# A change to a kernel

A Trainium2 kernel in Tile. Each change is traced through the code before it is run; then its result is given, and at the end why.

## The inputs

From the reference program:

~~~python
D_MODEL = 1024
BATCH = 1
SEQ = 512
DEPTH = 2
ATT_HEADS = 8
ATT_HEAD_DIM = 64
ATT_WIDTH = ATT_HEADS * ATT_HEAD_DIM
IDX_HEADS = 4
IDX_DIM = 64
TOPK_MAX = 256
Q_BLOCK = 128
M_HEADS = 4
M_HEAD_DIM = 128
M_WIDTH = M_HEADS * M_HEAD_DIM
CHUNK = 128
CONV_K = 4
D_FF = 2816
ROPE_THETA = 10000.0
EPS = 1e-6
IN_SIZES = (ATT_WIDTH, ATT_HEAD_DIM, ATT_HEAD_DIM, IDX_HEADS * IDX_DIM, IDX_DIM, IDX_HEADS, 2 * M_WIDTH, M_WIDTH, M_WIDTH, M_HEADS, M_HEADS)
IN_COLS = ATT_WIDTH + 2 * ATT_HEAD_DIM + IDX_HEADS * IDX_DIM + IDX_DIM + IDX_HEADS + 4 * M_WIDTH + 2 * M_HEADS
kernel_name = "hybrid_dsa_mlstm_macaron"
_drawn_inputs = setup_inputs
def setup_inputs(seed: int = 0) -> dict:
    key = jax.random.key(seed)
    keys = jax.random.split(key, 19)
    def nrm(k, shape, scale):
        return scale * jax.random.normal(k, shape, jnp.float32)
    mix_w = ATT_WIDTH + M_WIDTH
    return {
        "x": nrm(keys[0], (BATCH, SEQ, D_MODEL), 1.0),
        "ffn1_norm": 1.0 + nrm(keys[1], (DEPTH, D_MODEL), 0.02),
        "ffn1_w_gate": nrm(keys[2], (DEPTH, D_MODEL, D_FF), D_MODEL ** -0.5),
        "ffn1_w_up": nrm(keys[3], (DEPTH, D_MODEL, D_FF), D_MODEL ** -0.5),
        "ffn1_w_down": nrm(keys[4], (DEPTH, D_FF, D_MODEL), D_FF ** -0.5),
        "mix_norm": 1.0 + nrm(keys[5], (DEPTH, D_MODEL), 0.02),
        "w_in": nrm(keys[6], (DEPTH, D_MODEL, IN_COLS), D_MODEL ** -0.5),
        "conv_w": nrm(keys[7], (DEPTH, CONV_K, 1, 2 * M_WIDTH), CONV_K ** -0.5),
        "conv_b": nrm(keys[8], (DEPTH, 2 * M_WIDTH), 0.02),
        "gate_b": jnp.concatenate([nrm(keys[9], (DEPTH, M_HEADS), 0.1),
                                   3.0 + nrm(keys[10], (DEPTH, M_HEADS), 0.5)], axis=-1),
        "q_norm": 1.0 + nrm(keys[11], (DEPTH, ATT_HEAD_DIM), 0.02),
        "k_norm": 1.0 + nrm(keys[12], (DEPTH, ATT_HEAD_DIM), 0.02),
        "m_norm": 1.0 + nrm(keys[13], (DEPTH, M_HEADS, M_HEAD_DIM), 0.02),
        "w_out": nrm(keys[14], (DEPTH, mix_w, D_MODEL), mix_w ** -0.5),
        "ffn2_norm": 1.0 + nrm(keys[15], (DEPTH, D_MODEL), 0.02),
        "ffn2_w_gate": nrm(keys[16], (DEPTH, D_MODEL, D_FF), D_MODEL ** -0.5),
        "ffn2_w_up": nrm(keys[17], (DEPTH, D_MODEL, D_FF), D_MODEL ** -0.5),
        "ffn2_w_down": nrm(keys[18], (DEPTH, D_FF, D_MODEL), D_FF ** -0.5),
    }
def setup_inputs(seed=0):
    import zlib
    import numpy as np
    out = dict(_drawn_inputs(seed))
    spreads = {}
    factors = {'ffn1_norm': 3.039,
     'conv_b': 5.069,
     'q_norm': 8.0,
     'k_norm': 8.0,
     'm_norm': 4.462,
     'ffn2_norm': 4.321}
    for name, (base, spread) in spreads.items():
        noise = np.random.default_rng([zlib.crc32(name.encode()), seed]).standard_normal(out[name].shape)
        drawn = base * np.exp(spread * noise) if base else spread * noise
        out[name] = jnp.asarray(drawn.astype(out[name].dtype))
    for name, factor in factors.items():
        out[name] = (out[name] * factor).astype(out[name].dtype)
    return out
~~~

## The kernel

This version passes the check below. Parts that the changes do not touch are left out, as marked.

~~~python
import numpy as np
import concourse.bass as bass
import concourse.bacc as _bacc
import concourse.tile as tile
from concourse import bass_utils, mybir
F32 = mybir.dt.float32
F32R = mybir.dt.float32r
I32 = mybir.dt.int32
AF = mybir.ActivationFunctionType
ALU = mybir.AluOpType
AX = mybir.AxisListType
PSUM = bass.MemoryType.PSUM
P = 128
S = 512
D = 1024
DEPTH = 2
DFF = 2816
NKT = D // P
NB = S // P
FB = 256
NFB = DFF // FB
AH, AD = 8, 64
IH = 4
MH, MD = 4, 128
TOPK = 128
EPS = 1e-6
BIG = 1e30
FILL = -3.3e38
MARK = -3.4e38
UN = 1024
LAG = {"norm": 12, "prep": 3, "prep2": 4, "f0": 1, "q0": 12, "qprep": 5, "att": 2, "ml": 2, "hm": 9,
       "gates": 16, "ffn": 6, "ffn0": 8, "bc": 4, "g": 5, "fl": 1, "sc": 1, "attend": 3, "np": 1}
HEADS = (("o", 0), ("qk", 0), ("qk", 1), ("qk", 2), ("o", 1), ("qk", 3), ("o", 2), ("o", 3))
PLAIN = ((0, 0), (0, 1), (1, 0), (1, 1))
H = S // 2
WARM = 16
RAWS = 6
PRODUCTS = (("a11", "b11", 0, True), ("s2", "t2", 1, True), ("a12", "b21", 0, False), ("s1", "t1", 2, True),
            ("s3", "t3", 1, False), ("a22", "t4", 3, True), ("s4", "b22", 2, False))
DOWNS = {(1, 1): (), (5, 0): ((3, 0), (5, 1)), (5, 1): ((7, 2), (7, 3))}
START = (0, 4, 7)
POOLC = (0, 0)
PACE = {1: 2, 2: 1, 3: 1}
ORDER = (0, 1, 2, 3)
POOLU = tuple(range(4, 32))
GROUPS = [(0,)] + [(b, b + 1) for b in range(1, NFB, 2)]
BUFS = {"tmp": 4, "lg": 3, "pT": 2, "wi": 1, "wt": 1}
C_KI = 256
C_K = 320
C_W = 384
C_G = 388
C_V = 396
C_A = 460
class Trunk:
    def __init__(self, tc, t):
        self.tc = tc
        self.nc = tc.nc
        self.t = t
    def run(self):
        tc = self.tc
        with tc.tile_pool(name="const", bufs=1) as self.cp, \
             tc.tile_pool(name="wts", bufs=3) as self.wp, \
             tc.tile_pool(name="act", bufs=1) as self.ap_, \
             tc.tile_pool(name="tmp", bufs=4) as self.tp, \
             tc.tile_pool(name="sml", bufs=2) as self.sp, \
             tc.tile_pool(name="psm", bufs=4, space=PSUM) as self.pm, \
             tc.tile_pool(name="psa", bufs=3, space=PSUM) as self.pa:
            self.threads = []
            self.setup()
            with tc.manual_schedule(engines={mybir.EngineType.PE}):
                for l in range(DEPTH):
                    self.norm(self.g1[l], LAG["ffn"] if l else LAG["ffn0"])
                    self.ffn()
                    self.mixer(l)
                    self.norm(self.g2[l], LAG["ffn"])
                    self.ffn()
            for i in range(NKT):
                self.nc.sync.dma_start(self.t["out"][i], self.x[i])
    def spawn(self, gen, wait=0):
        self.threads.append([gen, wait])
    def tick(self):
        for th in list(self.threads):
            th[1] -= 1
            if th[1] <= 0:
                w = next(th[0], None)
                if w is None:
                    self.threads.remove(th)
                else:
                    th[1] = w
    def drain(self):
        while self.threads:
            self.tick()
    def join(self, flag):
        while not flag():
            self.tick()
    def setup(self):
        nc, cp, t = self.nc, self.cp, self.t
        self.x = []
        self.stream = []
        self.jobs = []
        self.last = []
        self.plan = self.ffn_plan()
        for l in range(DEPTH):
            self.ffn_units(l, "1")
            n0 = len(self.jobs)
            for u in range(4):
                self.add(t["w_a"][l, u], 2 * C_A)
# ... lines 108 to 110 left out
            for nm, h in HEADS:
                if nm == "o":
                    self.add(t["w_o"][l, h])
                else:
                    for i in range(2):
                        self.add(t["w_qk"][l, 2 * h + i])
            for u in range(8):
                self.add(t["w_out"][l, u])
            for i in POOLU:
                self.jobs[n0 + i] = self.jobs[n0 + i][:2] + (True,)
            self.ffn_units(l, "2")
        self.made = 0
# ... lines 123 to 126 left out
        for l in range(DEPTH):
            g = cp.tile([P, NKT], F32, name=f"g1_{l}", tag=f"g1_{l}")
            nc.scalar.dma_start(g, t["g1"][l])
            self.g1.append(g)
        for tag, shape, n in ([(f"y{c}{i}", [P, S], 1) for i in range(NKT) for c in "hl"] +
                              [("zah", [P, 4, S], 1), ("zal", [P, 4, S], 1), ("kT", [P, 4, S], 1),
                               ("qT", [P, AH, S], 1), ("s4a", [P, S], 4), ("s4b", [P, UN], 2)]):
            for _ in range(n):
                self.ap_.tile(shape, F32R, name=tag, tag=tag, bufs=n)
        warm = cp.tile([P, 1], F32, name="warm", tag="warm")
        nc.vector.memset(warm, 0.0)
        nc.scalar.activation(warm, warm, AF.Silu)
        self.ones = cp.tile([P, P], F32, name="ones", tag="ones")
        nc.gpsimd.memset(self.ones, 1.0)
        with self.tc.manual_schedule(engines={mybir.EngineType.PE}):
            ps = self.pa.tile([P, S], F32, name="aux", tag="aux")
            for _ in range(WARM):
                self.mm(ps[:, 0:P], self.ones, self.ones, True, True)
        with self.tc.high_priority(offset=20000):
            for i in range(NKT):
                xt = cp.tile([P, S], F32, name=f"x{i}", tag=f"x{i}")
                nc.sync.dma_start(xt, t["x"][i])
                self.x.append(xt)
                if i in START:
                    self.fetch()
        def const(nm, shape, src):
            c = cp.tile(shape, F32, name=nm, tag=nm)
            nc.sync.dma_start(c, src)
            return c
        self.zid = cp.tile([P, 3 * P], F32R, name="zid", tag="zid")
        z = self.tmp()[:, 0:3 * P]
        nc.sync.dma_start(z, t["ident"])
        nc.scalar.activation(self.zid, z, AF.Copy)
        z = self.zid.bitcast(F32)
        self.ident = z[:, P:2 * P]
        self.pick = cp.tile([32 + MH, MH], F32R, name="pick", tag="pick")
# ... lines 163 to 170 left out
    def ffn_plan(self):
        plan = [("U", 0, i) for i in range(4)]
        plan += [("U", 1, 0), ("U", 1, 1), ("D", 0, 0), ("D", 0, 1), ("U", 1, 2), ("U", 1, 3)]
        for gi in range(1, len(GROUPS)):
            for i, b in enumerate(GROUPS[gi]):
                if b == 1:
                    continue
                at = DOWNS.get((gi, i), ((3, 0), (5, 1)) if i == 0 else ((2, 2), (5, 3)))
                for p in range(7):
                    plan += [("D", gi - 1, u) for n, u in at if n == p]
                    plan.append(("Q", b, p))
                plan += [("D", gi - 1, u) for n, u in at if n == 7]
        return plan + [("D", len(GROUPS) - 1, u) for u in range(4)]
    def add(self, src, n=UN, dma=False):
        self.jobs.append((self.plain, (self.raw(src, n), n), dma))
    def raw(self, src, n=UN):
        self.stream.append((src, n))
        self.last.append(len(self.jobs))
        return len(self.stream) - 1
    def ffn_units(self, l, n):
        t = self.t
        for kind, b, i in self.plan:
            if kind == "U":
                m, u = PLAIN[i]
                self.add(t["w" + "gu"[m] + n][l, b, u], dma=b == 1 and (l > 0 or n == "2" or u == 1))
            elif kind == "D":
                self.add(t["wda" + n][l, i] if b == 0 else t["wdb" + n][l, b - 1, i], dma=b == 0)
            else:
                if i == 0:
                    q = {}
                form = PRODUCTS[i][0]
                new = {"a11": ("a11",), "s2": ("a21", "a22"), "a12": ("a12",)}.get(form, ())
                for nm in new:
                    q[nm] = self.raw(t["w" + "gu"[nm[1] == "2"] + n][l, b, int(nm[2]) - 1])
                for nm in {"s2": ("a11",), "s3": ("a11", "a21"), "a22": ("a22",), "s4": ("a12",)}.get(form, ()):
                    self.last[q[nm]] = len(self.jobs)
                self.jobs.append((self.form, (form, q), False))
    def fetch(self):
        src, n = self.stream[len(self.raws)]
        raw = self.wp.tile([P, UN], F32, name="raw", tag="raw", bufs=RAWS)
        self.nc.sync.dma_start(raw[:, :n], src)
        self.raws.append(raw)
    def got(self, i):
        while len(self.raws) <= i:
            self.fetch()
        return self.raws[i]
    def plain(self, i, n):
        return self.got(i)[:, :n]
    def form(self, nm, q):
        add, sub = ALU.add, ALU.subtract
        def comb(x, y, op, out=None):
            if out is None:
                out = self.ap_.tile([P, UN], F32, name="ws", tag="s4b", bufs=2)
            self.tc.keep_in_program_order(self.nc.gpsimd.tensor_tensor(out=out, in0=x, in1=y, op=op))
            return out
        if nm[0] == "a":
            return self.got(q[nm])
        if nm == "s2":
            q["s1"] = comb(self.got(q["a21"]), self.got(q["a22"]), add)
            q["s2"] = comb(q["s1"], self.got(q["a11"]), sub)
        elif nm == "s3":
            q["s3"] = comb(self.got(q["a11"]), self.got(q["a21"]), sub)
        elif nm == "s4":
            q["s4"] = comb(self.got(q["a12"]), q["s2"], sub, q["s2"])
        return q[nm]
    def unit(self, ahead=2):
        nc = self.nc
        while self.made < min(self.taken + 1 + ahead, len(self.jobs)):
            fn, args, pool = self.jobs[self.made]
            raw = fn(*args)
            n = raw.shape[-1]
            with self.tc.high_priority(offset=1000):
                hi = self.wp.tile([P, UN], F32R, name="whi", tag="whi")
                lo = self.wp.tile([P, UN], F32R, name="wlo", tag="wlo")
                nc.scalar.activation(hi[:, :n], raw, AF.Copy)
                if pool:
                    nc.scalar.activation(lo[:, :n], hi[:, :n].bitcast(F32), AF.Copy, scale=-1.0)
                    nc.gpsimd.dma_start(lo[:, :n], self.stream[args[0]][0], accum_op=ALU.add)
                else:
                    nc.vector.tensor_tensor(out=lo[:, :n], in0=raw, in1=hi[:, :n].bitcast(F32), op=ALU.subtract)
            self.made += 1
            self.loaded.append((hi, lo))
            while len(self.raws) < len(self.stream) and self.last[len(self.raws) - RAWS] < self.made:
                self.fetch()
        r = self.loaded[self.taken]
        self.loaded[self.taken] = None
        self.taken += 1
        return r
    def tmp(self, tag="tmp"):
        return self.tp.tile([P, S], F32, name=tag, tag=tag, bufs=BUFS[tag])
    def small(self, shape, nm):
        return self.sp.tile(shape, F32, name=nm, tag=nm)
    def mm(self, ps, lhsT, rhs, start, stop):
        self.nc.tensor.matmul(ps, lhsT, rhs, start=start, stop=stop)
    def mm3(self, ps, a, b, start, stop):
        self.mm(ps, a[0], b[0], start, False)
        self.mm(ps, a[0], b[1], False, False)
        self.mm(ps, a[1], b[0], False, stop)
    def rsqrt(self, ms, shape, out=None):
        nc = self.nc
        r = out if out is not None else self.small(shape, "rq_r")
        t = self.sp.tile(shape, I32, name="rq_t", tag="rq_t")
        e = self.small(shape, "rq_e")
        nc.vector.tensor_scalar(t, ms.bitcast(I32), 1, None, op0=ALU.logical_shift_right)
        nc.vector.tensor_scalar(r.bitcast(I32), t, -1, 0x5F3759DF, op0=ALU.mult, op1=ALU.add)
        for _ in range(3):
            nc.vector.scalar_tensor_tensor(e, r, -0.5, r, op0=ALU.mult, op1=ALU.mult)
            nc.vector.tensor_tensor(out=e, in0=e, in1=ms, op=ALU.mult)
            nc.vector.scalar_tensor_tensor(r, e, 1.5, r, op0=ALU.add, op1=ALU.mult)
        return r
    def norm(self, g, ffn=0):
# ... lines 282 to 284 left out
        if ffn:
            ya = [self.ap_.tile([P, 4, S], F32R, name=t, tag=t) for t in ("kT", "big")]
            yb = self.ap_.tile([P, 2, 4, S], F32R, name="qT", tag="qT")
        for i in range(NKT):
            if ffn:
                hi, lo = (ya[0][:, i, :], ya[1][:, i, :]) if i < 4 else (yb[:, 0, i - 4, :], yb[:, 1, i - 4, :])
            else:
                hi = self.ap_.tile([P, S], F32R, name=f"yh{i}", tag=f"yh{i}")
                lo = self.ap_.tile([P, S], F32R, name=f"yl{i}", tag=f"yl{i}")
# ... lines 294 to 302 left out
        self.rsb = self.ap_.tile([P, S], F32, name="rsb", tag="rsb")
# ... lines 304 to 306 left out
    def scale(self, acc):
        nc = self.nc
        ss = self.pa.tile([P, S], F32, name="aux", tag="aux")
# ... lines 310 to 318 left out
        bc = self.pa.tile([P, S], F32, name="aux", tag="aux")
        self.mm(bc, self.ones, dg, True, True)
        nc.scalar.activation(self.rsb, bc, AF.Copy)
        self.normed = True
        if self.gain is not None:
            self.rest = self.combine()
            next(self.rest)
    def combine(self):
        nc = self.nc
        self.yt = {}
        ys = [self.ap_.tile([P, 2, S], F32, name="ys", tag=t, bufs=n)
              for t, n in (("so", 2), ("so", 2), ("stk", 1), ("sc", 1))]
        def part(kh, sh):
            return [ys[2 * kh + p][:, :, sh * H:(sh + 1) * H] for p in range(2)]
        def scale(kh):
            for k in range(4 * kh, 4 * kh + 4):
                nc.vector.scalar_tensor_tensor(ys[k // 2][:, k % 2, :], self.x[k], self.gain[:, k:k + 1], self.rsb,
                                               op0=ALU.mult, op1=ALU.mult)
        def piece(pool, tag, bufs):
            return pool.tile([P, 2, H], F32, name="yc", tag=tag, bufs=bufs)
        def comb(out, x, y, eng):
            for p in range(2):
                eng.tensor_tensor(out=out[p], in0=x[p], in1=y[p], op=ALU.subtract)
        def op(tag, bufs=None):
            return self.ap_.tile([P, 2, H], F32R, name=tag, tag=tag, bufs=bufs)
        def split(nm, src, homes):
            self.yt[nm] = []
            for p in range(2):
                hi, lo = homes[2 * p:2 * p + 2]
                nc.scalar.activation(hi, src[p], AF.Copy)
                nc.vector.tensor_tensor(out=lo, in0=src[p], in1=hi.bitcast(F32), op=ALU.subtract)
                self.yt[nm].append((hi, lo))
        b11, b12, b21, b22 = [part(i, j) for i in range(2) for j in range(2)]
        t1 = [piece(self.tp, t, BUFS[t]) for t in ("wi", "wt")]
        t2 = [piece(self.ap_, "cv", 2) for _ in range(2)]
        scale(0)
        split("b11", b11, [op(t) for t in ("yh0", "yl0", "yh1", "yl1")])
        scale(1)
        comb(t1, b12, b11, nc.vector)
        comb(t2, b22, t1, nc.vector)
        split("t2", t2, [op(t) for t in ("yh2", "yl2", "yh3", "yl3")])
        split("b21", b21, [op(t) for t in ("yh4", "yl4", "yh5", "yl5")])
        comb(b12, b22, b12, nc.vector)
        comb(t2, t2, b21, nc.vector)
        split("t1", t1, [op(t) for t in ("yh6", "yl6", "yh7", "yl7")])
        yield
        split("t3", b12, [op("s4a", 4) for _ in range(4)])
        late = self.ap_.tile([P, 8, 2, H], F32R, name="qT", tag="qT")
        split("t4", t2, [late[:, i] for i in range(4)])
        split("b22", b22, [late[:, i] for i in range(4, 8)])
        yield
    def ffn(self):
        h = {}
        quad = None
        for kind, b, i in self.plan:
            gi = b if kind == "D" else (b + 1) // 2
            if kind != "D" and gi not in h:
                nf = 2 * len(GROUPS[gi])
                tags = ("zah", "zal") if gi % 2 else ("kT", "big")
                h[gi] = None
            if kind == "U":
                if i == 0:
                    ps = [[self.pm.tile([P, S], F32, name="mm", tag="mm") for _ in range(2)] for _ in range(2)]
                self.up_plain(ps, i)
                if i == 3:
                    if b == 0:
                        h[gi] = [self.ap_.tile([P, 2, S], F32R, name="h0", tag="s4b", bufs=2) for _ in range(2)]
                        with self.tc.high_priority(offset=500):
                            self.gate_plain(ps, h[gi])
                    else:
                        h[gi] = [self.ap_.tile([P, nf, S], F32R, name=t, tag=t) for t in tags]
                        next(self.rest)
                        with self.tc.high_priority(offset=500):
                            self.gate_plain(ps, h[gi])
            elif kind == "D":
                self.ffn_down(h[gi], 2 * len(GROUPS[gi]), i)
            else:
                if i == 0:
                    if h[gi] is None:
                        h[gi] = [self.ap_.tile([P, nf, S], F32R, name=t, tag=t) for t in tags]
                    quad = {}
                self.quad(quad, i, h[gi], 2 * (b - GROUPS[gi][0]))
    def up_plain(self, ps, i):
        m, u = PLAIN[i]
        hi, lo = self.unit()
        for k in range(4):
            for f in range(2):
                c = k * FB + f * P
                self.mm3(ps[m][f], (hi[:, c:c + P], lo[:, c:c + P]), self.y[u * 4 + k],
                         u == 0 and k == 0, u == 1 and k == 3)
            self.tick()
    def gate_plain(self, ps, h):
        nc = self.nc
        self.join(lambda: self.normed)
        gs = [self.tmp("lg") for _ in range(2)]
        for f in range(2):
            nc.vector.tensor_tensor(out=gs[f], in0=ps[0][f], in1=self.rsb, op=ALU.mult)
        for f in range(2):
            g = gs[f]
            nc.scalar.activation(g, g, AF.Silu)
            nc.vector.tensor_tensor(out=g, in0=g, in1=self.rsb, op=ALU.mult)
            t = self.tmp("pT")
            nc.vector.tensor_tensor(out=t, in0=ps[1][f], in1=g, op=ALU.mult)
            hi = h[0][:, f, :]
            nc.scalar.activation(hi, t, AF.Copy)
            nc.vector.tensor_tensor(out=h[1][:, f, :], in0=t, in1=hi.bitcast(F32), op=ALU.subtract)
    def quad(self, q, i, h, j):
        nc = self.nc
        nm, tn, bank, first = PRODUCTS[i]
        hi, lo = self.unit()
        if first:
            q[bank] = self.pm.tile([P, 2, H], F32, name="mm", tag="mm")
        ps = q[bank]
        for f in range(2):
            for k in range(4):
                c = slice(k * FB + f * P, k * FB + (f + 1) * P)
                y = self.yt[tn][k // 2]
                y = (y[0][:, k % 2, :], y[1][:, k % 2, :])
                for n, (a, r) in enumerate(((hi, y[0]), (hi, y[1]), (lo, y[0]))):
                    nc.tensor.matmul(ps[:, f, :], a[:, c], r, start=first and f == 0 and k == 0 and n == 0,
                                     stop=k == 3 and n == 2, skip_group_check=True)
            self.tick()
        def tile(tag):
            return self.tmp(tag).rearrange("p (f s) -> p f s", f=2)
        def put(g, u, sh):
            c = slice(sh * H, (sh + 1) * H)
            nc.vector.tensor_tensor(out=u, in0=u, in1=g, op=ALU.mult)
            nc.scalar.activation(h[0][:, j:j + 2, c], u, AF.Copy)
            nc.vector.tensor_tensor(out=h[1][:, j:j + 2, c], in0=u, in1=h[0][:, j:j + 2, c].bitcast(F32),
                                    op=ALU.subtract)
        with self.tc.high_priority(offset=300):
            self.assemble(q, nm, ps, tile, put)
    def assemble(self, q, nm, ps, tile, put):
        nc = self.nc
        if nm == "a11":
            q["q"] = tile("pT")
            nc.scalar.activation(q["q"], ps, AF.Copy)
        elif nm == "s2":
            q["u2"] = tile("lg")
            nc.vector.tensor_tensor(out=q["u2"], in0=ps, in1=q["q"], op=ALU.add)
        elif nm == "a12":
            q["g0"] = tile("pT")
            nc.scalar.activation(q["g0"], ps, AF.Silu)
        elif nm == "s3":
            q["u3"] = tile("lg")
            nc.vector.tensor_tensor(out=q["u3"], in0=ps, in1=q["q"], op=ALU.add)
            q["c22"] = tile("lg")
            nc.vector.tensor_tensor(out=q["c22"], in0=q[2], in1=q["u3"], op=ALU.add)
        elif nm == "a22":
            c21 = tile("tmp")
            nc.vector.tensor_tensor(out=c21, in0=q["u3"], in1=ps, op=ALU.subtract)
            put(q["g0"], c21, 0)
        elif nm == "s4":
            c12 = tile("tmp")
            nc.vector.tensor_tensor(out=c12, in0=ps, in1=q["u2"], op=ALU.add)
            nc.scalar.activation(c12, c12, AF.Silu)
            put(c12, q["c22"], 1)
    def ffn_down(self, h, nf, u):
        nc = self.nc
        w = UN // nf
        hi, lo = self.unit()
        for j in range(w // P):
            d = u * (w // P) + j
            ps = self.pa.tile([P, S], F32, name="aux", tag="aux")
            for f in range(nf):
                c = slice(f * w + j * P, f * w + (j + 1) * P)
                self.mm3(ps, (hi[:, c], lo[:, c]), (h[0][:, f, :], h[1][:, f, :]), f == 0, f == nf - 1)
                if f % 2:
                    self.tick()
            with self.tc.high_priority(offset=500):
                nc.vector.scalar_tensor_tensor(self.x[d], ps, 0.5, self.x[d], op0=ALU.mult, op1=ALU.add)
    def mixer(self, l):
        self.norm(self.gm[l])
        self.flips = 0
        self.fronted = False
        self.chosen = {0}
        self.conv = {}
# ... lines 496 to 504 left out
        self.join(lambda: self.fronted)
        self.so = {}
        for nm, h in HEADS:
            if nm == "o":
                self.proj_o(h)
            else:
                self.proj_qk(l, h, 0)
                self.proj_qk(l, h, 1)
# ... lines 513 to 517 left out
    def proj_tok(self, n):
        ps = [self.pm.tile([P, S], F32, name="mm", tag="mm") for _ in range(NB)]
        for u in range(4):
            hi, lo = self.unit()
            for b in range(NB):
                c = slice(b * P, (b + 1) * P)
                for k in range(2):
                    y = self.y[u * 2 + k]
                    w = slice(k * n, (k + 1) * n)
                    self.mm3(ps[b][:, :n], (y[0][:, c], y[1][:, c]), (hi[:, w], lo[:, w]),
                             u == 0 and k == 0, u == 3 and k == 1)
                self.tick()
        return ps
    def tables(self, row, c0, nm):
        nc = self.nc
        g = row[:, c0:c0 + AD].unsqueeze(1).to_broadcast([P, NB, AD])
        if nm == "ktab":
            t = self.tmp("wt").rearrange("p (b d) -> p b d", b=NB)
        else:
            t = self.ap_.tile([P, NB, 2 * AD], F32, name=nm, tag="hn")
# ... lines 538 to 547 left out
        return t
    def rotate(self, out, x, tab, n, tmp, eng):
        nc = self.nc
        def bc(a, m):
            return a.unsqueeze(1).to_broadcast([P, n, m])
        nc.vector.tensor_tensor(out=tmp, in0=x, in1=bc(tab[:, 0:AD], AD), op=ALU.mult)
        eng.tensor_tensor(out=out[:, :, 0:32], in0=x[:, :, 32:64], in1=bc(tab[:, AD:AD + 32], 32), op=ALU.mult)
        eng.tensor_tensor(out=out[:, :, 32:64], in0=x[:, :, 0:32], in1=bc(tab[:, AD + 32:2 * AD], 32),
                                op=ALU.mult)
        nc.vector.tensor_tensor(out=out, in0=out, in1=tmp, op=ALU.add)
    def proj_a(self, l):
        nc = self.nc
        row = self.ap_.tile([P, 136], F32, name="row", tag="row")
# ... lines 561 to 563 left out
        ps = self.proj_tok(C_A)
        a = self.ap_.tile([P, NB, C_V], F32, name="pa", tag="big")
        self.v = self.ap_.tile([P, NB, AD], F32, name="v", tag="v")
# ... lines 567 to 576 left out
        self.w = self.ap_.tile([P, NB, IH], F32, name="widx", tag="widx")
        nc.vector.tensor_scalar(self.w, a[:, :, C_W:C_W + IH], IH ** -0.5 * AD ** -0.5, None, op0=ALU.mult)
        self.gp = self.ap_.tile([P, NB, 2 * MH], F32, name="gp", tag="gp")
        nc.vector.tensor_tensor(out=self.gp, in0=a[:, :, C_G:C_G + 8],
                                in1=row[:, 128:136].unsqueeze(1).to_broadcast([P, NB, 8]), op=ALU.add)
        self.qiT = self.ap_.tile([P, IH, S], F32R, name="qiT", tag="zah")
        self.kT = self.ap_.tile([P, 4, S], F32R, name="kT", tag="kT")
        self.spawn(self.front(a, rk, ktab))
        self.spawn(self.gates(), LAG["gates"])
    def front(self, a, rk, ktab):
        nc = self.nc
        sts = []
        def prep(b):
# ... lines 590 to 599 left out
            pair = self.ap_.tile([P, 2, 4, P], F32R, name="stk", tag="so", bufs=2)
# ... lines 601 to 610 left out
        scs = self.ap_.tile([P, 9 * P], F32, name="sc", tag="sc")
# ... lines 612 to 632 left out
        self.spawn(self.select())
    def stack(self, src, st):
        nc = self.nc
        nc.scalar.activation(st[:, :, 0:AD], src, AF.Copy)
        nc.vector.tensor_tensor(out=st[:, :, AD:P], in0=src, in1=st[:, :, 0:AD].bitcast(F32), op=ALU.subtract)
        return st
    def flip(self, st, dst, g, b):
        nc = self.nc
        pt = self.pa.tile([P, 4, P], F32, name="aux", tag="aux")
        for j in range(0, 4, 2):
            self.mm(pt[:, j:j + 2, :], st[:, j, :], self.zid[:, P:3 * P], True, False)
            self.mm(pt[:, j:j + 2, :], st[:, j + 1, :], self.zid[:, 0:2 * P], False, True)
        with self.tc.high_priority(offset=2000):
            nc.scalar.activation(dst[:, g:g + 4, b * P:(b + 1) * P], pt, AF.Copy)
    def gates(self):
# ... lines 648 to 663 left out
        ps = self.pa.tile([P, S], F32, name="aux", tag="aux")
# ... lines 665 to 667 left out
        b = self.ap_.tile(n, F32, name="g_b", tag="g_b")
# ... lines 669 to 671 left out
        self.u = self.ap_.tile(n, F32, name="g_u", tag="g_u")
        nc.vector.tensor_tensor(out=self.u, in0=gp[:, :, 0:MH], in1=b, op=ALU.subtract)
        yield LAG["g"]
        pu = self.pa.tile([P, S], F32, name="aux", tag="aux")
        for c in range(NB):
            nc.tensor.transpose(pu[0:MH, c * P:(c + 1) * P], self.u[:, c, :], self.ident)
        with self.tc.high_priority(offset=2000):
# ... lines 679 to 690 left out
        self.mhl = self.ap_.tile([32 + MH, S], F32R, name="g_m", tag="g_m")
# ... lines 692 to 695 left out
        pt = self.pa.tile([P, S], F32, name="aux", tag="aux")
# ... lines 697 to 702 left out
        self.em = self.ap_.tile(n, F32, name="g_em", tag="g_em")
        nc.scalar.activation(self.em, mt, AF.Exp, scale=-1.0)
        self.mpb = self.ap_.tile([P, MH, NB], F32, name="g_mpb", tag="g_mpb")
        nc.vector.tensor_copy(self.mpb, pt[:, 16:32].rearrange("p (h c) -> p h c", c=NB))
    def proj_q(self, l):
        nc = self.nc
        ps = self.proj_tok(512)
        self.qT = self.ap_.tile([P, AH, S], F32R, name="qT", tag="qT")
        qa = []
        for b in range(NB):
            qa.append(self.ap_.tile([P, S], F32, name="qa", tag="s4a", bufs=4))
            nc.scalar.activation(qa[b], ps[b], AF.Copy, scale=self.rs[:, b:b + 1])
        self.spawn(self.qprep(qa))
    def qprep(self, qa):
        nc = self.nc
        ms = self.sp.tile([P, NB, AH], F32, name="qms", tag="qms", bufs=1)
# ... lines 719 to 724 left out
        rqs = self.rsqrt(ms, [P, NB, AH], out=self.sp.tile([P, NB, AH], F32, name="qrs", tag="qrs", bufs=1))
        for b in range(NB):
# ... lines 727 to 733 left out
            pair = self.ap_.tile([P, 2, 4, P], F32R, name="stk", tag="stk")
# ... lines 735 to 742 left out
    def score(self, qb, h, sc):
# ... lines 744 to 746 left out
        ps = self.pa.tile([P, S], F32, name="aux", tag="aux")
# ... lines 748 to 771 left out
    def attention(self):
        nc = self.nc
        zh = self.ap_.tile([P, 4, S], F32R, name="zah", tag="zah")
        zl = self.ap_.tile([P, 4, S], F32R, name="zal", tag="zal")
        self.zatt = (zh, zl)
        live = []
        heads = [(qb, h) for qb in ORDER for h in range(AH)]
        at = None
        step = 0
        while heads or live or at:
            if at:
                qb, a = at
                at = None
                tt = self.pa.tile([P, 4, P], F32, name="aux", tag="aux")
# ... lines 786 to 791 left out
            if live and live[0]["at"] + 1 + LAG["att"] <= step and "pT" in live[0]:
                it = live.pop(0)
                qb, h, nk = it["qb"], it["h"], it["qb"] + 1
                if h == 0:
                    op = self.pa.tile([P, S], F32, name="op", tag="op", bufs=1)
# ... lines 797 to 807 left out
            for it in live:
                if "pT" not in it and it["at"] + LAG["att"] <= step:
                    nk = it["qb"] + 1
                    n = nk * P
                    pt = self.pa.tile([P, S], F32, name="aux", tag="aux")
# ... lines 813 to 818 left out
            if heads and heads[0][0] in self.chosen and heads[0][0] < self.flips:
# ... lines 820 to 824 left out
                ps = self.pa.tile([P, S], F32, name="aux", tag="aux")
# ... lines 826 to 836 left out
    def proj_v(self):
        nc = self.nc
        ps = self.proj_tok(512)
        self.va = self.ap_.tile([P, NB, MH, MD + 1], F32, name="va", tag="big")
        nc.gpsimd.memset(self.va[:, :, :, MD:MD + 1], 1.0)
        for b in range(NB):
            nc.scalar.activation(self.va[:, b, :, 0:MD], ps[b].rearrange("p (h d) -> p h d", d=MD), AF.Copy,
                                 scale=self.rs[:, b:b + 1])
    def proj_chan(self):
        hi, lo = self.unit()
        ps = self.pm.tile([P, S], F32, name="mm", tag="mm")
        for k in range(NKT):
            c = slice(k * P, (k + 1) * P)
            self.mm3(ps, (hi[:, c], lo[:, c]), self.y[k], k == 0, k == NKT - 1)
            if k % 2:
                self.tick()
        return ps
    def proj_o(self, h):
        nc = self.nc
        ps = self.proj_chan()
        if h % 2 == 0:
            self.so2 = self.ap_.tile([P, 2, S], F32, name="so", tag="so", bufs=2)
        so = self.so2[:, h % 2, :]
        nc.vector.tensor_tensor(out=so, in0=ps, in1=self.rsb, op=ALU.mult)
        nc.scalar.activation(so, so, AF.Tanh, scale=0.5)
        self.so[h] = so
    def proj_qk(self, l, h, i):
        nc = self.nc
        ps = self.proj_chan()
        raw = self.ap_.tile([P, S + 4], F32, name="cv", tag="cv", bufs=2)
        nc.gpsimd.memset(raw[:, 0:3], 0.0)
        with self.tc.high_priority(offset=1500):
            nc.vector.tensor_tensor(out=raw[:, 3:3 + S], in0=ps, in1=self.rsb, op=ALU.mult)
            w = self.cw[l][:, i * MH + h, :]
            if i == 0:
                self.qk = self.ap_.tile([P, 2, S], F32, name="qk", tag="s4b", bufs=2)
# ... lines 873 to 887 left out
    def mlstm(self, l, h):
# ... lines 889 to 893 left out
        mb = self.pm.tile([P, S], F32, name="mm", tag="mm")
        self.mm(mb, self.pick[:, h:h + 1].to_broadcast([32 + MH, P]), self.mhl, True, True)
        wi = self.tmp("wi")
# ... lines 897 to 899 left out
        wt = self.tmp("wt")
# ... lines 901 to 906 left out
        st = self.pm.tile([P, S], F32, name="mm", tag="mm")
# ... lines 908 to 913 left out
        nc.vector.scalar_tensor_tensor(sw, st, dsc, wt, op0=ALU.mult, op1=ALU.mult)
        qw = q
        nc.gpsimd.tensor_tensor(out=qw[:, P:S], in0=q[:, P:S], in1=wi[:, P:S], op=ALU.mult)
        kp = self.pm.tile([P, S], F32, name="mm", tag="mm")
# ... lines 918 to 925 left out
        pc = self.pm.tile([P, NB - 1, MD + 1], F32, name="mm", tag="mm")
# ... lines 927 to 929 left out
        for c in range(NB - 1):
            nx = self.sp.tile([P, MD + 1], F32, name="cst", tag="cst", bufs=3)
# ... lines 932 to 938 left out
        hn = self.ap_.tile([P, NB, MD + 1], F32, name="hn", tag="hn")
        for c in range(0, NB, 2):
            np_ = self.pm.tile([P, 2, MD + 1], F32, name="mm", tag="mm")
# ... lines 942 to 964 left out
        hm = self.ap_.tile([P, NB, MD], F32, name="hm", tag="s4a", bufs=4)
# ... lines 966 to 970 left out
        pt = self.pa.tile([P, S], F32, name="aux", tag="aux")
# ... lines 972 to 974 left out
        nc.vector.scalar_tensor_tensor(zt, self.so[h], 1.0, pt, op0=ALU.add, op1=ALU.mult)
        zh = self.ap_.tile([P, S], F32R, name=f"yh{h + 4}", tag=f"yh{h + 4}")
        zl = self.ap_.tile([P, S], F32R, name=f"yl{h + 4}", tag=f"yl{h + 4}")
        g = self.mn[l][:, h:h + 1]
        nc.scalar.activation(zh, zt, AF.Copy, scale=g)
        nc.vector.scalar_tensor_tensor(zl, zt, g, zh.bitcast(F32), op0=ALU.mult, op1=ALU.subtract)
        self.z[h] = (zh, zl)
    def out_proj(self, z):
        nc = self.nc
        for u in range(4):
            hi, lo = self.unit()
            for j in range(2):
                d = 2 * u + j
                ps = self.pm.tile([P, S], F32, name="mm", tag="mm")
# ... lines 989 to 994 left out
def trunk(tc, t):
    Trunk(tc, t).run()
# ... lines 997 to 1000 left out
    def cols(w):
        return c(w.reshape(DEPTH, 2, 4, P, NFB, FB).transpose(0, 4, 1, 3, 2, 5)).reshape(DEPTH, NFB, 2, P, UN)
    def pairs(w, n):
        return c(w.reshape(DEPTH, 4, 2, P, n).transpose(0, 1, 3, 2, 4)).reshape(DEPTH, 4, P, 2 * n)
    def gains(g):
        return c(g.reshape(DEPTH, NKT, P).transpose(0, 2, 1))
# ... lines 1007 to 1039 left out
_KERNEL_INPUTS = ["x", "ffn1_norm", "ffn1_w_gate", "ffn1_w_up", "ffn1_w_down", "mix_norm", "w_in", "conv_w",
                  "conv_b", "gate_b", "q_norm", "k_norm", "m_norm", "w_out", "ffn2_norm", "ffn2_w_gate",
                  "ffn2_w_up", "ffn2_w_down"]
def kernel(**inputs):
    t = layouts(**{k: np.asarray(inputs[k]) for k in _KERNEL_INPUTS})
    nc = _bacc.Bacc("TRN2", target_bir_lowering=False, num_devices=1,
                    dynamic_dma_scratch_size=4096)
    aps = {k: nc.dram_tensor(f"{k}_dram", v.shape, mybir.dt.from_np(v.dtype), kind="ExternalInput").ap()
           for k, v in t.items()}
    aps["out"] = nc.dram_tensor("out_0_dram", (NKT, P, S), F32, kind="ExternalOutput").ap()
    with tile.TileContext(nc) as tc:
        trunk(tc, aps)
    r = bass_utils.run_bass_kernel_spmd(nc, [{f"{k}_dram": v for k, v in t.items()}], core_ids=[0])
    o = r.results[0]["out_0_dram"]
    return np.ascontiguousarray(o.reshape(D, S).T).reshape(1, S, D)
~~~

## The check

Each version is built for the chip and then run in the instruction-level simulator with its race detector on. The run must end, and the outputs must be finite and agree with the reference within bounds. A version can fail by a data race, a semaphore race, a deadlock, NaN or inf, wrong values, a read of memory that it has not written, or a refusal by the build. The simulator fills memory that was never written with NaN and refuses most reads of bytes that still belong to an earlier tile. Tile gives a tile its slot at its first write; tiles of one tag take their slots in the order in which the code first writes them, while other ready work may be reordered; a deadlock over slots is found when the kernel is built.

## Change 1, to the kernel above

~~~diff
--- before.py
+++ after.py
@@ -37,7 +37,9 @@
 RAWS = 6
 PRODUCTS = (("a11", "b11", 0, True), ("s2", "t2", 1, True), ("a12", "b21", 0, False), ("s1", "t1", 2, True),
             ("s3", "t3", 1, False), ("a22", "t4", 3, True), ("s4", "b22", 2, False))
-DOWNS = {(1, 1): (), (5, 0): ((3, 0), (5, 1)), (5, 1): ((7, 2), (7, 3))}
+CHUNKS = {0: ((2, 0, 0), (4, 0, 1), (7, 1, 0)), 1: ((4, 1, 1),)}
+LASTCH = {0: ((2, 0, 0), (4, 0, 1)), 1: ((7, 1, 0), (7, 1, 1))}
+FORMS = ("b11", "t1", "b21", "t2", "t3", "t4", "b22")
 START = (0, 4, 7)
 POOLC = (0, 0)
 PACE = {1: 2, 2: 1, 3: 1}
@@ -95,7 +97,7 @@
             self.tick()
     def setup(self):
         nc, cp, t = self.nc, self.cp, self.t
-        self.x = []
+        self.x, self.x2 = [], []
         self.stream = []
         self.jobs = []
         self.last = []
@@ -144,9 +146,10 @@
                 self.mm(ps[:, 0:P], self.ones, self.ones, True, True)
         with self.tc.high_priority(offset=20000):
             for i in range(NKT):
-                xt = cp.tile([P, S], F32, name=f"x{i}", tag=f"x{i}")
-                nc.sync.dma_start(xt, t["x"][i])
-                self.x.append(xt)
+                if i % 2 == 0:
+                    self.x2.append(cp.tile([P, 2, S], F32, name=f"x{i}", tag=f"x{i}"))
+                self.x.append(self.x2[-1][:, i % 2, :])
+                nc.sync.dma_start(self.x[i], t["x"][i])
                 if i in START:
                     self.fetch()
         def const(nm, shape, src):
@@ -175,11 +178,11 @@
             for i, b in enumerate(GROUPS[gi]):
                 if b == 1:
                     continue
-                at = DOWNS.get((gi, i), ((3, 0), (5, 1)) if i == 0 else ((2, 2), (5, 3)))
-                for p in range(7):
-                    plan += [("D", gi - 1, u) for n, u in at if n == p]
-                    plan.append(("Q", b, p))
-                plan += [("D", gi - 1, u) for n, u in at if n == 7]
+                at = () if gi == 1 else (LASTCH if gi == len(GROUPS) - 1 else CHUNKS)[i]
+                for p in range(8):
+                    plan += [("S", gi - 1, (u, c)) for n, u, c in at if n == p]
+                    if p < 7:
+                        plan.append(("Q", b, p))
         return plan + [("D", len(GROUPS) - 1, u) for u in range(4)]
     def add(self, src, n=UN, dma=False):
         self.jobs.append((self.plain, (self.raw(src, n), n), dma))
@@ -195,6 +198,18 @@
                 self.add(t["w" + "gu"[m] + n][l, b, u], dma=b == 1 and (l > 0 or n == "2" or u == 1))
             elif kind == "D":
                 self.add(t["wda" + n][l, i] if b == 0 else t["wdb" + n][l, b - 1, i], dma=b == 0)
+            elif kind == "S":
+                u, part = i
+                if part == 0:
+                    d = {"x": self.raw(t["wdb" + n][l, b - 1, 2 * u])}
+                    self.jobs.append((self.dform, ("x", d), False))
+                    d["y"] = self.raw(t["wdb" + n][l, b - 1, 2 * u + 1])
+                    self.jobs.append((self.dform, ("w1", d), False))
+                else:
+                    self.last[d["x"]] = len(self.jobs)
+                    self.jobs.append((self.dform, ("w2", d), False))
+                    self.last[d["y"]] = len(self.jobs)
+                    self.jobs.append((self.dform, ("a22", d), False))
             else:
                 if i == 0:
                     q = {}
@@ -216,6 +231,25 @@
         return self.raws[i]
     def plain(self, i, n):
         return self.got(i)[:, :n]
+    def dform(self, nm, d):
+        add, sub = ALU.add, ALU.subtract
+        if nm == "x":
+            return self.got(d["x"])
+        x, y = self.got(d["x"]), self.got(d["y"])
+        a11, a12, a21, a22 = x[:, :S], x[:, S:], y[:, :S], y[:, S:]
+        if nm == "a22":
+            return a22
+        def comb(out, p, q, op):
+            self.tc.keep_in_program_order(self.nc.gpsimd.tensor_tensor(out=out, in0=p, in1=q, op=op))
+        w = self.ap_.tile([P, UN], F32, name="wd", tag={"w1": "stk", "w2": "sc"}[nm])
+        if nm == "w1":
+            d["w1"] = w
+            comb(w[:, S:], a21, a22, add)
+            comb(w[:, :S], w[:, S:], a11, sub)
+        else:
+            comb(w[:, :S], a11, a21, sub)
+            comb(w[:, S:], a12, d["w1"][:, :S], sub)
+        return w
     def form(self, nm, q):
         add, sub = ALU.add, ALU.subtract
         def comb(x, y, op, out=None):
@@ -370,34 +404,131 @@
     def ffn(self):
         h = {}
         quad = None
+        self.hform = {}
+        self.ring = None
+        last = len(GROUPS) - 1
         for kind, b, i in self.plan:
-            gi = b if kind == "D" else (b + 1) // 2
-            if kind != "D" and gi not in h:
-                nf = 2 * len(GROUPS[gi])
-                tags = ("zah", "zal") if gi % 2 else ("kT", "big")
-                h[gi] = None
+            gi = b if kind in "DS" else (b + 1) // 2
             if kind == "U":
                 if i == 0:
                     ps = [[self.pm.tile([P, S], F32, name="mm", tag="mm") for _ in range(2)] for _ in range(2)]
                 self.up_plain(ps, i)
                 if i == 3:
                     if b == 0:
-                        h[gi] = [self.ap_.tile([P, 2, S], F32R, name="h0", tag="s4b", bufs=2) for _ in range(2)]
+                        h[b] = [self.ap_.tile([P, 2, S], F32R, name="h0", tag="s4b", bufs=2) for _ in range(2)]
                         with self.tc.high_priority(offset=500):
-                            self.gate_plain(ps, h[gi])
+                            self.gate_plain(ps, h[b])
                     else:
-                        h[gi] = [self.ap_.tile([P, nf, S], F32R, name=t, tag=t) for t in tags]
                         next(self.rest)
+                        self.ring = [self.ap_.tile([P, 2, 2, 2, H], F32R, name="hf", tag=t)
+                                     for t in ("zah", "zal", "kT", "big")]
+                        h[b] = self.stage()
                         with self.tc.high_priority(offset=500):
-                            self.gate_plain(ps, h[gi])
+                            self.gate_plain(ps, None, h[b])
+                            self.first(gi, h[b])
             elif kind == "D":
-                self.ffn_down(h[gi], 2 * len(GROUPS[gi]), i)
+                self.ffn_down([h[k] for k in GROUPS[gi]], 2 * len(GROUPS[gi]), i)
+            elif kind == "S":
+                self.down_quad(gi, *i)
             else:
                 if i == 0:
-                    if h[gi] is None:
-                        h[gi] = [self.ap_.tile([P, nf, S], F32R, name=t, tag=t) for t in tags]
                     quad = {}
-                self.quad(quad, i, h[gi], 2 * (b - GROUPS[gi][0]))
+                    if gi < last:
+                        h[b] = self.stage()
+                    else:
+                        h[b] = [self.ap_.tile([P, 2, S], F32R, name="hl", tag=t, bufs=n)
+                                for t, n in ((("so", 2), ("so", 2)) if b == GROUPS[gi][0] else (("stk", 1), ("sc", 1)))]
+                self.quad(quad, i, gi, b, h)
+    def stage(self):
+        return self.ap_.tile([P, 2, 2, H], F32, name="he", tag="so", bufs=2)
+    def hsplit(self, gi, nm, src):
+        nc = self.nc
+        n = (7 * gi + FORMS.index(nm)) % 8
+        t = self.ring[n // 2][:, n % 2]
+        nc.scalar.activation(t[:, 0], src, AF.Copy)
+        nc.vector.tensor_tensor(out=t[:, 1], in0=src, in1=t[:, 0].bitcast(F32), op=ALU.subtract)
+        self.hform[gi, nm] = t
+    def piece(self, tag):
+        return self.tmp(tag).rearrange("p (f s) -> p f s", f=2)
+    def first(self, gi, e):
+        self.hsplit(gi, "b11", e[:, 0])
+        t1 = self.piece("wi")
+        self.nc.gpsimd.tensor_tensor(out=t1, in0=e[:, 1], in1=e[:, 0], op=ALU.subtract)
+        self.hsplit(gi, "t1", t1)
+        self.t1 = t1
+    def second(self, gi, e1, e2, sh):
+        nc = self.nc
+        if sh == 0:
+            self.hsplit(gi, "b21", e2[:, 0])
+            return
+        t2 = self.piece("wt")
+        nc.vector.tensor_tensor(out=t2, in0=e2[:, 1], in1=self.t1, op=ALU.subtract)
+        self.hsplit(gi, "t2", t2)
+        nc.gpsimd.tensor_tensor(out=e1[:, 1], in0=e2[:, 1], in1=e1[:, 1], op=ALU.subtract)
+        self.hsplit(gi, "t3", e1[:, 1])
+        nc.gpsimd.tensor_tensor(out=e2[:, 0], in0=t2, in1=e2[:, 0], op=ALU.subtract)
+        self.hsplit(gi, "t4", e2[:, 0])
+        self.hsplit(gi, "b22", e2[:, 1])
+    def down_quad(self, gi, u, part):
+        nc = self.nc
+        rows = self.x2[2 * u:2 * u + 2]
+        def x(r, sh):
+            return rows[r][:, :, sh * H:(sh + 1) * H]
+        def add(r, sh, v, eng, op=ALU.add):
+            eng.tensor_tensor(out=x(r, sh), in0=x(r, sh), in1=v, op=op)
+        def bank(tag):
+            return self.pa.tile([P, 2, H], F32, name=tag, tag=tag, bufs=1 if tag == "op" else None)
+        def mul(w, o, nm, ps, first):
+            hi, lo = w
+            t = self.hform[gi, nm]
+            for j in range(2):
+                for k in range(2):
+                    c = slice(o + k * FB + j * P, o + k * FB + (j + 1) * P)
+                    for n, (a, r) in enumerate(((hi, 0), (hi, 1), (lo, 0))):
+                        nc.tensor.matmul(ps[:, j, :], a[:, c], t[:, r, k, :],
+                                         start=first and j == 0 and k == 0 and n == 0,
+                                         stop=k == 1 and n == 2, skip_group_check=True)
+                self.tick()
+        def tile(tag):
+            return self.ap_.tile([P, 2, H], F32, name="dq", tag=tag, bufs=2 if tag == "cv" else None)
+        if part == 0:
+            d = self.dq = {}
+            w = self.unit()
+            d[0] = bank("aux")
+            mul(w, 0, "b11", d[0], True)
+            with self.tc.high_priority(offset=300):
+                d["q"] = tile("cv")
+                nc.scalar.activation(d["q"], d[0], AF.Copy)
+            v = self.unit(1)
+            d[1] = bank("aux")
+            mul(v, 0, "t2", d[1], True)
+            with self.tc.high_priority(offset=300):
+                u2 = tile("hn")
+                nc.vector.tensor_tensor(out=u2, in0=d[1], in1=d["q"], op=ALU.add)
+                add(0, 1, u2, nc.gpsimd)
+            d[2] = bank("aux")
+            mul(v, S, "t1", d[2], True)
+            mul(w, S, "b21", d[0], False)
+            with self.tc.high_priority(offset=300):
+                add(0, 0, d[0], nc.vector)
+        else:
+            d = self.dq
+            w = self.unit()
+            mul(w, 0, "t3", d[1], False)
+            with self.tc.high_priority(offset=300):
+                u3 = tile("cv")
+                nc.vector.tensor_tensor(out=u3, in0=d[1], in1=d["q"], op=ALU.add)
+                add(1, 1, d[2], nc.vector)
+                add(1, 0, u3, nc.gpsimd)
+                add(1, 1, u3, nc.gpsimd)
+            v = self.unit(1)
+            d[3] = bank("op")
+            mul(v, 0, "t4", d[3], True)
+            with self.tc.high_priority(offset=300):
+                add(1, 0, d[3], nc.vector, ALU.subtract)
+            mul(w, S, "b22", d[2], False)
+            with self.tc.high_priority(offset=300):
+                add(0, 1, d[2], nc.vector)
     def up_plain(self, ps, i):
         m, u = PLAIN[i]
         hi, lo = self.unit()
@@ -407,7 +538,7 @@
                 self.mm3(ps[m][f], (hi[:, c:c + P], lo[:, c:c + P]), self.y[u * 4 + k],
                          u == 0 and k == 0, u == 1 and k == 3)
             self.tick()
-    def gate_plain(self, ps, h):
+    def gate_plain(self, ps, h, e=None):
         nc = self.nc
         self.join(lambda: self.normed)
         gs = [self.tmp("lg") for _ in range(2)]
@@ -417,12 +548,16 @@
             g = gs[f]
             nc.scalar.activation(g, g, AF.Silu)
             nc.vector.tensor_tensor(out=g, in0=g, in1=self.rsb, op=ALU.mult)
+            if e is not None:
+                nc.vector.scalar_tensor_tensor(e[:, :, f, :], ps[1][f].rearrange("p (h s) -> p h s", h=2), 0.5,
+                                               g.rearrange("p (h s) -> p h s", h=2), op0=ALU.mult, op1=ALU.mult)
+                continue
             t = self.tmp("pT")
             nc.vector.tensor_tensor(out=t, in0=ps[1][f], in1=g, op=ALU.mult)
             hi = h[0][:, f, :]
             nc.scalar.activation(hi, t, AF.Copy)
             nc.vector.tensor_tensor(out=h[1][:, f, :], in0=t, in1=hi.bitcast(F32), op=ALU.subtract)
-    def quad(self, q, i, h, j):
+    def quad(self, q, i, gi, b, h):
         nc = self.nc
         nm, tn, bank, first = PRODUCTS[i]
         hi, lo = self.unit()
@@ -441,11 +576,19 @@
         def tile(tag):
             return self.tmp(tag).rearrange("p (f s) -> p f s", f=2)
         def put(g, u, sh):
+            if gi < len(GROUPS) - 1:
+                e = h[b]
+                nc.vector.scalar_tensor_tensor(e[:, sh], u, 0.5, g, op0=ALU.mult, op1=ALU.mult)
+                if b == GROUPS[gi][1]:
+                    self.second(gi, h[b - 1], e, sh)
+                elif sh:
+                    self.first(gi, e)
+                return
             c = slice(sh * H, (sh + 1) * H)
+            hi, lo = h[b]
             nc.vector.tensor_tensor(out=u, in0=u, in1=g, op=ALU.mult)
-            nc.scalar.activation(h[0][:, j:j + 2, c], u, AF.Copy)
-            nc.vector.tensor_tensor(out=h[1][:, j:j + 2, c], in0=u, in1=h[0][:, j:j + 2, c].bitcast(F32),
-                                    op=ALU.subtract)
+            nc.scalar.activation(hi[:, :, c], u, AF.Copy)
+            nc.vector.tensor_tensor(out=lo[:, :, c], in0=u, in1=hi[:, :, c].bitcast(F32), op=ALU.subtract)
         with self.tc.high_priority(offset=300):
             self.assemble(q, nm, ps, tile, put)
     def assemble(self, q, nm, ps, tile, put):
@@ -482,7 +625,7 @@
             ps = self.pa.tile([P, S], F32, name="aux", tag="aux")
             for f in range(nf):
                 c = slice(f * w + j * P, f * w + (j + 1) * P)
-                self.mm3(ps, (hi[:, c], lo[:, c]), (h[0][:, f, :], h[1][:, f, :]), f == 0, f == nf - 1)
+                self.mm3(ps, (hi[:, c], lo[:, c]), [v[:, f % 2, :] for v in h[f // 2]], f == 0, f == nf - 1)
                 if f % 2:
                     self.tick()
             with self.tc.high_priority(offset=500):
~~~

### Trace

1. Hunks, in order.
 - Constants: `DOWNS` becomes `CHUNKS`, `LASTCH`, `FORMS`.
 - `setup`: residual rows pair up as `x2` tiles [P,2,S]; `x[i]` is a slice.
 - `ffn_plan`: "S" entries replace "D" for groups 1 to 4.
 - `ffn_units`: four jobs per S pair (x, w1, w2, a22).
 - `dform`: new; `wd` tiles in tags "stk" (w1) and "sc" (w2), written by GpSimd.
 - `ffn`: `ring` of four tiles in zah, zal, kT, big; `he` in "so"; `hl` for the last group in so/so and stk/sc.
 - `hsplit`, `first`, `second`, `down_quad`: new; ring slots, three aux banks and the "op" bank, cv and hn temporaries.
 - `gate_plain`, `quad`, `put`, `ffn_down`: adapted to per-block h.

2. Shapes and groups. `NFB` = 2816/256 = 11, so GROUPS is (0), (1,2), (3,4), (5,6), (7,8), (9,10); last = 5. A ring tile is 2·2·2·256 = 2048 elements, 8 KiB, the same as [P,4,S]. `he` is 1024 elements, 4 KiB, the size of the "so" tile. `wd` is 1024 elements; "stk" held 2·4·128 = 1024 and "sc" 1152. `dq` is 512 elements; cv holds 516 and hn 4·129 = 516. `hl` is 1024. No tag grows, so space is not in question.

3. Engine legality. `add(0, 1, u2, nc.gpsimd)` and the u3 adds use SBUF tiles only; the adds that take `d[n]` from PSUM run on `nc.vector`, each with one PSUM input. The GpSimd ops in `first`, `second` and `dform` use SBUF. The Trainium skill's PSUM page bars GpSimd from PSUM; nothing here touches it. `gate_plain` takes `ps[1][f]` (PSUM) and `g` (SBUF) on VectorE: legal.

4. PSUM in `down_quad`. Does any bank lose its partial sum? d[0]: b11 with start at j=0,k=0,n=0, then b21 without. The start clears the bank's bits, j=1 overwrites clear bits, b21 adds. The read of d[0] into `q` between them is a synchronised partial read, which the PSUM page allows. d[1] takes t2 then t3; d[2] takes t1 then b22; d[3] is alone in "op". Each has one start in its own bank. Part 0 uses the three aux slots; d[1], d[2] stay live until part 1, leaving one aux slot. Quads use "mm" only. Attention, the other printed user of "op", is not running in these phases. This holds.

5. Algebra of the Strassen-type form. r00 = a11b11+a12b21; d[2]+q+d[1] parts feed (0,1), (1,0), (1,1), as in `assemble`. w1's lower half is (a21+a22)−a11, matching s2, and `comb(w[:, S:], a12, d["w1"][:, :S], sub)` matches s4. No mismatch.

6. Raw ring, RAWS = 6. x and y stay live until w2 and a22, with `last` raised accordingly. Between S(u,0) and S(u,1) the stream adds at most one quad's four raws: x, y plus four is six. No slot is needed sooner.

7. Ring slots: `n = (7 * gi + FORMS.index(nm)) % 8`. Group 1: b11→7, t1→0, b21→1, t2→2, t3→3, t4→4, b22→5; slot 6 free. Group 2: b11→(14)%8 = 6, t1→15%8 = 7, b21→0. So the new t1 replaces the old b11. When is that? `first` for block 3 runs in quad p=6 (`elif sh`). `CHUNKS[0]` has `(7, 1, 0)`: in the plan S(1,(1,0)) follows Q(3,6). Then `mul(w, 0, "b11", d[0], True)` reads slot 7, which by program order already holds group 2's t1. These are slices of one live tile, so no tile rule objects; dependencies order the read after the write. Rows of u=1 take a11·t1 in place of a11·b11, in groups 2, 3 and 4 of every ffn. Finite, wrong numbers.

8. Other ring reuse. S(1,1) at p=4 of block 4 reads t3, t4, b22 of the old group; `second` writes b21 at p=5 and the rest at p=6, after it. The old t1 and b21 were read at p=7 of the first block. Only b11 is hit.

9. "so" slots, 2. `combine`'s `ys` take so, so, stk, sc; all of its readers are emitted by `next(self.rest)`, before `stage()`. `he` of blocks b and b+1 release after their splits, before the next group's first put. `hl` of block 9 takes both "so" slots after blocks 7 and 8 are finished. Fine.

10. Tags "stk" and "sc", one slot each (pool bufs=1). For block 10, `(("stk", 1), ("sc", 1))` gives `hl` hi = stk, lo = sc. First writes: `put(q["g0"], c21, 0)` in quad p=5: hi then lo. Who else takes these tags later? `LASTCH[1]` = ((7,1,0),(7,1,1)), so S(4,(1,·)) follows Q(10,6) and its jobs are x, w1, w2, a22 directly after the seven Q jobs. When is w1 formed? `while self.made < min(self.taken + 1 + ahead, ...)` with ahead 2 makes jobs taken to taken+2. The call for Q p=5 makes at most p5, p6, x. The call for Q p=6 makes w1. That call is after quad 5's put in code order.

11. Hence in "stk" the order of first writes is: `hl` hi of block 10, then `wd` w1. The w1 `comb` on GpSimd needs the slot of `hl` hi. That tile is read by `ffn_down([h[9], h[10]], ...)` (`h[f // 2]`, f = 2,3) in the plan's final D entries, which come after both S entries. PE is under `manual_schedule`, so its order is the code's: S matmuls `mul(v, 0, "t2", ...)` precede the D matmuls. Those S matmuls need whi/wlo made from w1. Cycle: w1 waits for the release of `hl` hi, the release waits for the D matmuls, these wait for the S matmuls, these wait for w1. "sc" repeats it with `hl` lo and w2.

12. Can reordering break the cycle? Writes of one tag keep code order, so w1 cannot take "stk" first. High priority around the put does not matter. Both S and D are PE work in fixed order. No second slot exists. The cycle closes in the first ffn.

13. Earlier groups: w1 and w2 of groups 1 to 3, and of group 4's u=0, are formed before `hl` is written at Q(10,5) and are consumed in PE order before that; no cycle there.

14. Ranking: the slot cycle is certain and is found when the kernel is built, before any value is computed; the b11 overwrite of step 7 would give wrong values only in a run. The forecast is a deadlock over "stk"/"sc". Lines left out (`norm`, `scale`, `qprep`) do not bear on either finding.

Verdict before the run: it deadlocks (chance of passing: 3 in 100).

### Result

The version deadlocked.

~~~text
DeadlockException: Deadlock detected!
Tile row_14529 (needed by I-14530, InstDMACopy from kernel.py::704) is waiting for a slot of tag 'row' (without tag= or offset=, a tile's tag is its name) of pool 'act' (bufs=1); all of that tag's slots are held by row_4097.
Tile g_m_15349 (needed by I-15350, InstTensorScalarPtr from kernel.py::835) is waiting for a slot of tag 'g_m' (without tag= or offset=, a tile's tag is its name) of pool 'act' (bufs=1); all of that tag's slots are held by g_m_4917.
Tile raw_3783 (needed by I-3784, InstDMACopy from kernel.py::226) is waiting for a slot of tag 'raw' (without tag= or offset=, a tile's tag is its name) of pool 'wts' (bufs=6); all of that tag's slots are held by raw_3430, raw_3437, raw_3609, raw_3611, raw_3643, raw_3675.
Tile wd_3739 (needed by I-3740, InstTensorTensor from kernel.py::243) is waiting for a slot of tag 'stk' of pool 'act' (bufs=1); all of that tag's slots are held by hl_3539.
If the tiles on a line above must be live at the same time, raise bufs= for their tag or give some of them another tag.
  line 1193, in kernel: with tile.TileContext(nc) as tc:
~~~

## Trying a fix

Steps 10 and 11 found it: wd_3739, w1 of the last S pair, waits on tag 'stk' held by hl_3539, block 10's hi; raw, row and g_m queue behind. Both last parts must precede Q(10,5). Step 7's `b11` overwrite needs its reader before Q(b,6).

~~~diff
--- before.py
+++ after.py
@@ -38,6 +38,6 @@
 PRODUCTS = (("a11", "b11", 0, True), ("s2", "t2", 1, True), ("a12", "b21", 0, False), ("s1", "t1", 2, True),
             ("s3", "t3", 1, False), ("a22", "t4", 3, True), ("s4", "b22", 2, False))
-CHUNKS = {0: ((2, 0, 0), (4, 0, 1), (7, 1, 0)), 1: ((4, 1, 1),)}
-LASTCH = {0: ((2, 0, 0), (4, 0, 1)), 1: ((7, 1, 0), (7, 1, 1))}
+CHUNKS = {0: ((2, 0, 0), (4, 0, 1), (6, 1, 0)), 1: ((4, 1, 1),)}
+LASTCH = {0: ((2, 0, 0), (4, 0, 1)), 1: ((2, 1, 0), (4, 1, 1))}
 FORMS = ("b11", "t1", "b21", "t2", "t3", "t4", "b22")
 START = (0, 4, 7)
~~~

Block 10 now repeats block 9's placing: `w1` and `w2` are formed and read before `put` writes `hl`. The moved S part reads the old `b11` before `first` writes `t1` over it. Raws stay within six: `a11`, `a21`, `a22`, x, y, `a12` in block 10, and `a12`, x, y plus three of the next block elsewhere. A second fault hidden by the build failure, in the ring or the PSUM banks, is the remaining risk; the recount found none. Chance of passing: 77 in 100.

The patched version passed the check.

The run confirms that the deadlock is gone and the outputs agree, but not on a chip; the `b11` move was not tested alone. The patch cures both faults at their order. It gives up S matmuls between Q(10,6) and the final `ffn_down`. "Both last parts must precede Q(10,5)" is stricter than the rule. While `hl` keeps these tags, what must come before `put` in Q(10,5) is the forming of w1 and w2, and the `unit` call of Q(10,5) forms jobs up to two ahead before that `put`. With `(2, 1, 0)`, the part `(7, 1, 1)` would still have w2 formed in time. Likewise, moving the `b11` reader is one cure, not the only one.

## Why change 1 failed

Two orders decide this. Tile gives the slots of a tag in code order of first writes and frees one after its last reader; `manual_schedule` fixes PE to the code's order. With one slot, an earlier tile whose last reader waits for the later tile, whether through data or through the fixed order of an engine, can never be released. Before the change `h` lay in 's4b' for group 0 and in 'zah', 'zal', 'kT' and 'big' for the later groups, and the unit jobs formed nothing in 'stk' or 'sc'.

The `b11` fault has another rule: slices of one live tile have no slot wait. Dependencies follow program order, so a read placed after an overwrite takes the new data.

On a chip. The build stops while the instructions are being ordered, so no program exists and nothing reaches a chip.

The trace in hindsight. The forecast was right. Steps 10 to 12 decided it; the 'sc' repeat for w2 is not shown by the message. One step is false: step 2 says "No tag grows", but tags `x0`, `x2`, `x4` and `x6` double to [P, 2, S]; the odd `x` tags go, so the total space is unchanged and the forecast is not affected. Step 7 is loose at "in groups 2, 3 and 4 of every ffn": the wrong products are `down_quad` of groups 1, 2 and 3, read while groups 2, 3 and 4 run; group 4's own are safe, since no group 5 calls `first`. Its slot arithmetic holds: new t1 is 7(gi+1)+1 = 7gi+8, which modulo 8 is the old b11's slot. No run showed that fault by itself. The patched version lacks it: `(6, 1, 0)` puts the read of the old b11 before Q(b,6), where `first` writes t1.

To carry over. When a change gives a result tile a tag that scratch also uses, list the first writes in code order, including jobs made ahead. Where a later tile must wait for an earlier tile's slot, as it always must with one slot, check that the earlier tile's last reader does not itself wait for the later tile, whether through data or through the fixed order of an engine. In a ring of slices inside live tiles, check also that each old slice is read, in code order, before it is overwritten.
